# A change to a kernel

A Trainium2 kernel in Tile. Each change is traced through the code before it is run; then its result is given, and at the end why.

## The inputs

From the reference program:

~~~python
D_MODEL = 2048
BATCH = 1
SEQ = 512
DEPTH = 1
DEC_BATCH = 8
DEC_SEQ = 4
PAST_LEN = 2048
PAGE_SIZE = 128
A_HEADS = 8
A_KV_HEADS = 4
A_HEAD_DIM = 128
A_WIDTH = A_HEADS * A_HEAD_DIM
A_KV_WIDTH = A_KV_HEADS * A_HEAD_DIM
IDX_HEADS = 16
IDX_DIM = 64
TOPK_MAX = 256
Q_BLOCK = 128
ROPE_THETA = 10000.0
CHUNK = 128
B_GROUPS = 8
B_GROUP_DIM = 128
B_WIDTH = B_GROUPS * B_GROUP_DIM
N_MEM = 256
M_HEADS = 4
M_HEAD_DIM = 256
M_WIDTH = M_HEADS * M_HEAD_DIM
EPS = 1e-6
SPLIT_SIZES = (A_WIDTH, A_KV_WIDTH, A_KV_WIDTH, IDX_HEADS * IDX_DIM, IDX_DIM, IDX_HEADS, A_WIDTH,
               B_WIDTH, B_WIDTH, B_WIDTH,
               M_WIDTH, M_WIDTH,
               D_MODEL, D_MODEL, D_MODEL)
D_IN = sum(SPLIT_SIZES)
kernel_name = "hybrid_dsa_chunkmlp_memxattn_step"
_gather_rows = jax.vmap(lambda rows, idx: rows[idx])
_first_inputs = setup_inputs
_narrow_inputs = setup_inputs
~~~

The reference program's inputs, by name, type and shape:

~~~text
x_prompt: float32 [1, 512, 2048]
x_sample: float32 [8, 4, 2048]
cache_k: float32 [160, 128, 4, 128]
cache_v: float32 [160, 128, 4, 128]
cache_kidx: float32 [160, 128, 64]
cache_mem_k: float32 [8, 256, 4, 256]
cache_mem_v: float32 [8, 256, 4, 256]
page_table: int32 [8, 16]
mem_prompt: float32 [1, 256, 2048]
g_pre: float32 [2048]
w_in: float32 [2048, 15440]
g_q: float32 [128]
g_k: float32 [128]
g_mq: float32 [256]
g_mk: float32 [256]
g_mem: float32 [2048]
w_mem_kv: float32 [2048, 2048]
g_sgu: float32 [1024]
w_s: float32 [8, 128, 128]
b_s: float32 [8, 128]
w_pa: float32 [1024, 2048]
w_pb: float32 [1024, 2048]
w_pc: float32 [1024, 2048]
w_out: float32 [2048, 2048]
~~~

## The kernel

This version passes the check below. Parts that the changes do not touch are left out, as marked.

~~~python
from collections import deque
from contextlib import ExitStack
import concourse.bass as bass
import concourse.tile as tile
from concourse import mybir
from concourse._compat import with_exitstack
F32 = mybir.dt.float32
F32R = mybir.dt.float32r
BF16 = mybir.dt.bfloat16
I32 = mybir.dt.int32
U32 = mybir.dt.uint32
AF = mybir.ActivationFunctionType
OP = mybir.AluOpType
AX = mybir.AxisListType
PSUM = bass.MemoryType.PSUM
DRAM = bass.MemoryType.DRAM
D = 2048
KT = 16
TP = 512
NS = 32
T = TP + NS
TH = T // 2
EPS = 1e-6
MASKED = -2.0e38
TAKEN = -3.0e38
SA = 128.0 ** -0.5
SC = 256.0 ** -0.5
PW = 512
NRAW = 6
NW = 4
# ... lines 31 to 36 stand in the diff
C_AG, C_BU, C_BV, C_BG, C_CQ, C_CG, C_RA, C_RB, C_RC = (
    3152, 4176, 5200, 6224, 7248, 8272, 9296, 11344, 13392)
class Engine:
    def __init__(self, flow, engine, key):
        self.flow, self.engine, self.key = flow, engine, key
    def __getattr__(self, op):
        f = getattr(self.engine, op)
        def call(*args, **kwargs):
            r = f(*args, **kwargs)
            self.flow.enter(self.key, op, args, kwargs)
            return r
        return call
class Flow:
# ... lines 50 to 56 stand in the diff
        seen = self.tags.setdefault(tn.tag, [])
        n = bufs or tn.bufs or tn.tag_meta.bufs
        if len(seen) >= n:
            self.ready[tn.name] = self.used.get(seen[-n], 0.0)
        seen.append(tn.name)
        return ap
    def sooner(self, a, b, margin):
        now = self.t["pe"]
        return max(self.t[a], now) + margin <= max(self.t[b], now)
    def due(self, *aps):
        return max(self.ready.get(a.tensor.name, 0.0) for a in aps) + SLACK
    def enter(self, key, op, args, kwargs):
        aps = []
        for x in list(args) + list(kwargs.values()):
            if isinstance(x, bass.AP):
                aps.append(x)
            elif isinstance(x, bass.IndirectOffsetOnAxis):
                aps.append(x.ap)
        out = kwargs.get("out", args[0] if args else None)
        outs = [a for a in (out, kwargs.get("accum_out")) if isinstance(a, bass.AP)]
        ins = [a for a in aps if not any(a is o for o in outs)]
# ... lines 78 to 88 stand in the diff
        for a in ins:
            m = 1
            for d in a.shape[1:]:
                m *= d
            if key != "pe":
                n = max(n, m)
        if key == "pe":
            if op == "transpose":
                c = 0.109
            elif ins[0].dtype == F32R:
                c = n / 2400 + 0.003 if n >= 192 or ins[0].shape[-1] <= 32 else 0.213
            else:
                c = max(n / 600, 0.213) / (4 if kwargs.get("tile_position") else 1)
        elif "dma" in op:
            size = 4 * n * out.shape[0]
            self.t[key] = start + (1.1 if key == "pool" else 0.1)
            start += 1.7 if key == "pool" else 1.0
            self.t["dma"] = max(start, self.t["dma"]) + size / 360e3
            end = self.t["dma"] + 1.0
            for a in aps:
                self.used[a.tensor.name] = max(self.used.get(a.tensor.name, 0.0), end)
            for a in outs:
                self.ready[a.tensor.name] = end
                self.by[a.tensor.name] = "dma"
            return
        elif key == "act":
            c = n / 1200 + (0.19 if "accum_out" in kwargs else 0.09)
            func = args[2] if op == "activation" else None
            if func in (AF.Exp, AF.Sigmoid) and func != self.table:
# ... lines 118 to 124 stand in the diff
        end = start + c
        self.log(key, op, start, end)
        self.t[key] = end
        for a in aps:
            self.used[a.tensor.name] = max(self.used.get(a.tensor.name, 0.0), end)
# ... lines 130 to 135 stand in the diff
        w = s[1]
        return w is None or (w() if callable(w) else w <= self.t["pe"] + 0.05)
    def _step(self, s):
        try:
            s[1] = next(s[0])
            return True
        except StopIteration:
            return False
    def run(self, main, side):
        side = [[g, None] for g in side]
        main = [main, None]
        while main or side:
            moved = False
            for s in list(side):
                n = 0
                while n < 6 and self._awake(s):
# ... lines 152 to 168 left out
def decoder_step(
    ctx: ExitStack, tc: tile.TileContext,
    x_prompt, x_sample, cache_k, cache_v, cache_kidx, cache_mem_k, cache_mem_v, page_table,
    mem_prompt, g_pre, w_in, g_q, g_k, g_mq, g_mk, g_mem, w_mem_kv, g_sgu, w_s, b_s,
# ... lines 173 to 175 left out
):
    nc = tc.nc
    flow = Flow()
    V, S, G, PE, SP = (Engine(flow, e, k) for e, k in (
        (nc.vector, "dve"), (nc.scalar, "act"), (nc.gpsimd, "pool"), (nc.tensor, "pe"), (nc.sync, "sp")))
    due = flow.due
    xp = x_prompt.rearrange("b s d -> (b s) d")
    xs = x_sample.rearrange("b t d -> (b t) d")
    mem = mem_prompt.rearrange("b s d -> (b s) d")
    yp = y_prompt.rearrange("b s d -> (b s) d")
    ys = y_sample.rearrange("b t d -> (b t) d")
    consts = ctx.enter_context(tc.tile_pool(name="consts", bufs=1))
# ... lines 188 to 190 left out
    zp = ctx.enter_context(tc.tile_pool(name="zp", bufs=2, space=PSUM))
    sp = ctx.enter_context(tc.tile_pool(name="sp", bufs=1, space=PSUM))
    dram = ctx.enter_context(tc.tile_pool(name="dram", bufs=1, space=DRAM))
# ... lines 194 to 208 left out
    oa_d = scratch("oa_d", [1024, T])
    oc_d = scratch("oc_d", [1024, T])
    ga_d = scratch("ga_d", [1024, T])
    gb_d = scratch("gb_d", [1024, T])
    gc_d = scratch("gc_d", [1024, T])
# ... lines 214 to 217 left out
    def sm(shape, name, dt=F32, bufs=None):
        return flow.tile(small, shape, dt, name, bufs=bufs)
    def psum_tile(tag):
        return flow.tile(sp, [128, 512], F32, tag, bufs=2 if tag == "pa" else 1)
    def psum(tag):
        t = psum_tile(tag)
        yield due(t)
        return t
    def bcast(dst, src_ap, n, parts=128):
        SP.dma_start(dst, bass.AP(tensor=src_ap.tensor, offset=src_ap.offset, ap=[[0, parts], [1, n]]))
    ident = consts.tile([128, 128], F32, name="ident")
    warm = consts.tile([128, 1], F32, name="warm")
    G.memset(warm, 0.0)
    S.activation(warm, warm, AF.Identity, scale=1.0)
    G.memset(ident, 0.0)
    G.affine_select(out=ident, in_=ident, pattern=[[-1, 128]], compare_op=OP.not_equal,
                    fill=1.0, base=0, channel_multiplier=1)
    junks = deque(consts.tile([128, 256], BF16, name="junk_v%d" % i) for i in range(4))
# ... lines 236 to 245 stand in the diff
        v, i, y, t = (sm([128, 8], name + x, dt, bufs=2)[:p, :w]
                      for x, dt in (("v", F32), ("i", I32), ("y", F32), ("t", F32)))
        V.tensor_scalar(v, ss, 1.0 / n, EPS, op0=OP.mult, op1=OP.add)
        V.tensor_scalar(i, v.bitcast(I32), 1, None, op0=OP.logical_shift_right)
        V.tensor_scalar(i, i, -1.0, 1597463007.0, op0=OP.mult, op1=OP.add)
        cur = i.bitcast(F32)
        for _ in range(3):
            V.tensor_mul(t, cur, cur)
# ... lines 254 to 257 left out
    def split_from(hi, lo, src):
        S.copy(hi, src)
        V.tensor_sub(lo, src, hi)
    def mm3(out, a, b, start=True, stop=True):
        PE.matmul(out, a[0], b[0], start=start, stop=False)
        PE.matmul(out, a[0], b[1], start=False, stop=False)
        PE.matmul(out, a[1], b[0], start=False, stop=stop)
    def tr(out, in_):
        p = in_.shape[0]
        PE.transpose(out, in_, ident[:p, :p])
# ... lines 268 to 270 left out
    class Weights:
# ... lines 272 to 284 left out
        def stream(self):
            i = 0
            while i < len(self.parts):
                while self.loaded < min(i + NRAW, len(self.parts)):
# ... lines 289 to 293 left out
                pool = ep if i < len(mem_units) * 16 and i % 2 else wp
                hi, lo = (flow.tile(pool, [128, PW], F32R, x, bufs=4)[:, :n] for x in ("whi", "wlo"))
                S.copy(hi, raw)
                (G if flow.sooner("pool", "dve", PM) else V).tensor_sub(lo, raw, hi)
# ... lines 298 to 318 left out
    def columns(w, c0, m, kts, rhs, done, cond=None):
# ... lines 320 to 322 left out
        def emit(z, h, hl):
            for kk in range(n):
                kt = h * n + kk
                xh, xl = rhs(kt)
                for wt, xt in ((0, 0), (0, 1), (1, 0)):
                    for a in range(2):
                        PE.matmul(z[:m, a, :TH], hl[wt][:, kk, :], (xh, xl)[xt][:, a * TH:(a + 1) * TH],
                                  start=(kt == 0 and wt + xt == 0), stop=(kt == kts - 1 and wt == 1))
                if kk % 2 == 1:
                    yield
# ... lines 333 to 338 stand in the diff
    gB = ep.tile([128, D], F32, name="gB")
    flags = {}
    def have(*names):
        return lambda: all(n in flags for n in names)
    def xin():
        return flow.tile(ep, [128, D], F32, "xin", bufs=2)
    def sumsq_rows(src, n, p):
        jk = flow.tile(ep, [128, D], BF16, "junk", bufs=1)
        ss = sm([128, 1], "ss")
        S.activation(jk[:p], src, AF.Square, accum_out=ss[:p])
        return ss[:p]
    def early_stream():
        rows = []
        for t in range(2):
            mt = xin()
            for q in range(2):
                cs = slice(q * 1024, (q + 1) * 1024)
                SP.dma_start(mt[:, cs], mem[t * 128:(t + 1) * 128, cs])
            rows.append(mt)
        for _ in range(NRAW):
# ... lines 359 to 362 left out
        yield due(grows)
        tr(gps[:, :18], grows)
        V.tensor_copy(gT, gps[:, :18])
        tags = ("pa", "pa", "pp", "ps")
        n = 0
        for q in range(4):
            for t in range(2):
                yield due(rows[t])
                tp = yield from psum(tags[n % 4])
                n += 1
                for kk in range(4):
                    kt = q * 4 + kk
                    tr(tp[:, kk * 128:(kk + 1) * 128], rows[t][:, kt * 128:(kt + 1) * 128])
                yield due(tp)
                for m in range(2):
                    for kk in range(4):
# ... lines 379 to 382 left out
                        if m == 0:
                            S.activation(hi, src, AF.Identity, scale=gcol)
                        else:
                            V.scalar_tensor_tensor(lo, src, gcol, hi, op0=OP.mult, op1=OP.subtract)
            flags["mem%d" % q] = 1
        for t in range(2):
            ss = sumsq_rows(rows[t], D, 128)
            flags["memrs%d" % t] = rsqrt(ss, D, 128, 1, "mrs%d" % t)
        flags["mem"] = 1
# ... lines 392 to 409 left out
        for t in range(5):
# ... lines 411 to 413 left out
            for q in range(4):
                yield due(xt)
                tp = yield from psum(tags[n % 4])
                n += 1
                for kk in range(4):
                    kt = q * 4 + kk
                    tr(tp[:, kk * 128:kk * 128 + p], xt[:p, kt * 128:(kt + 1) * 128])
                yield due(tp)
                src = tp.rearrange("p (k t) -> p k t", k=4)[:, :, :p]
                split_from(hT[0][:, q * 4:q * 4 + 4, t * 128:t * 128 + p],
                           hT[1][:, q * 4:q * 4 + 4, t * 128:t * 128 + p], src)
            fetch(t + 2)
        flags["h"] = 1
    def h_rhs(kt):
        return hT[0][:, kt, :], hT[1][:, kt, :]
    def mem_unit(c):
# ... lines 430 to 432 left out
        def emit(z, h, hl):
            for kk in range(n):
                kt = h * n + kk
                while "mem%d" % (kt // 4) not in flags:
                    yield have("mem%d" % (kt // 4))
# ... lines 438 to 441 left out
        def done(z):
            mos = []
            for t in range(2):
                mo = flow.tile(ep, [128, 512], F32, "mo", bufs=3)
                S.activation(mo, z[:, t, :], AF.Identity, scale=flags["memrs%d" % t])
                mos.append(mo)
            for t in range(2):
                mo = mos[t]
                if c < 2:
                    ss = sm([128, 2], "ss2")
# ... lines 452 to 465 left out
        return Unit(parts, emit, done, after=have("mem"))
# ... lines 467 to 471 left out
    def keep_z(job, m=128):
        def done(z):
            zc = flow.tile(mpool["z"], [128, T], F32, "zc", bufs=NZ)
            S.copy(halves(zc[:m]), z[:m])
            live[0] += 1
            jobs.append(job(zc))
        return done
    def r_done(n, f):
        def done(z):
            sg = flow.tile(mpool["r"], [128, T], F32, "rz", bufs=1)
            S.activation(halves(sg), z, AF.Sigmoid)
            SP.dma_start(r_d[n][f * 128:(f + 1) * 128, :], sg)
        return done
    def in_unit(c0, job, m=128):
        return columns(w_in, c0, m, KT, h_rhs, keep_z(job, m), zfree)
    r_units = deque(columns(w_in, c0 + f * 128, 128, KT, h_rhs, r_done(n, f))
                    for n, c0 in (("b", C_RB), ("c", C_RC), ("a", C_RA)) for f in range(KT))
    mem_units = [mem_unit(c) for c in range(4)]
    in_units = []
    JOB = {}
    def late(name, *a):
        return lambda zc: JOB[name](zc, *a)
    def with_r(unit, n=1):
        in_units.append(unit)
        for _ in range(n):
            if r_units:
                in_units.append(r_units.popleft())
    first = in_unit(C_AQI, late("qi", 0))
    first.cond = lambda: zfree() and "h" in flags
    in_units.append(first)
    for m in range(1, 8):
        in_units.append(in_unit(C_AQI + m * 128, late("qi", m)))
    in_units.append(in_unit(C_AKI, late("ki"), 80))
    for g in range(4):
        in_units.append(in_unit(C_AK + g * 128, late("k", g)))
        with_r(in_unit(C_AV + g * 128, late("v", g)))
        in_units.append(in_unit(C_AQ + 2 * g * 128, late("q", 2 * g)))
        with_r(in_unit(C_AQ + (2 * g + 1) * 128, late("q", 2 * g + 1)))
    for g in range(8):
        with_r(in_unit(C_BV + g * 128, late("bv", g)), g % 2)
# ... lines 512 to 522 stand in the diff
        in_units.append(in_unit(C_AG + f * 128, late("gate", f, oa_d, ga_d, "oa")))
    tail_units = []
    while r_units:
        (in_units if len(r_units) > 3 else tail_units).append(r_units.popleft())
    o_parts = {}
    mT = []
    mstate = {}
    def o_rhs(n):
        return lambda k: o_parts[n, k]
    def merge_done(n, f):
        def done(z):
            mstate["evac"](n, f, z)
        return done
    merge_units = []
    for n, w in (("b", w_pb), ("c", w_pc), ("a", w_pa)):
        for f in range(KT):
            u = columns(w, f * 128, 128, 8, o_rhs(n), merge_done(n, f))
            u.cond = (lambda n: lambda: (n, 7) in o_parts)(n)
            merge_units.append(u)
    out_units = [columns(w_out, f * 128, 128, KT, lambda k: (mT[0][:, k, :], mT[1][:, k, :]),
                         (lambda f: lambda z: mstate["out"](f, z))(f)) for f in range(KT)]
    weights.add(mem_units + in_units + tail_units + merge_units + out_units)
    wstream = weights.stream()
    class Until:
        def __init__(self, gen):
            self.gen, self.wait, self.over = gen, None, False
        def phase(self, limit):
            while not self.over and not limit():
# ... lines 551 to 566 left out
    flow.run(phase_main(mem_units, "mem"), [early_stream(), ws.phase(lambda: "mem" in ended)])
    early.close()
    side = ExitStack()
    def pool(name):
        return side.enter_context(tc.tile_pool(name=name, bufs=1))
# ... lines 572 to 575 left out
        return flow.tile(tpool, [128, T], dt, name, tag="tp", bufs=4)
    def KK(name="kk", dt=F32R, n=512):
        return flow.tile(kpool, [128, T], dt, name, tag="kk", bufs=8)[:, :n]
    def PT(name="pt", dt=F32):
        return flow.tile(apool, [128, 512], dt, name, tag="pt", bufs=4)
    def PH(name="ph", dt=F32R):
        return flow.tile(apool, [128, 512], dt, name, tag="ph", bufs=4)
# ... lines 583 to 590 left out
    def v4(ap, a=4):
        return ap[:, :512].rearrange("p (a b) -> p a b", a=a)
# ... lines 593 to 610 left out
    def rope_rows(src, blk, cos, sin, p):
        sw = TP_("sw")
        for b in range(p // blk):
            o, i = b * blk, (b ^ 1) * blk
            S.copy(sw[o:o + blk], src[i:i + blk])
        V.tensor_mul(src[:p], src[:p], cos[:p])
        G.tensor_mul(sw[:p], sw[:p], sin[:p])
        yield due(sw)
        V.tensor_add(src[:p], src[:p], sw[:p])
    def sample_tr(src, n=128):
        tp = yield from psum("pp")
        tr(tp[:NS, :n], src[:n, TP:])
        yield due(tp)
        o = sm([NS, 128], "orow2", bufs=3)
        S.copy(o[:, :n], tp[:NS, :n])
        yield due(o)
        return o[:, :n]
    def prompt_tr(src, n=128):
        tp = yield from psum("pp")
        for t in range(4):
            tr(tp[:, t * n:(t + 1) * n], src[:n, t * 128:(t + 1) * 128])
        yield due(tp)
        return tp[:, :4 * n].rearrange("p (t c) -> p t c", t=4)
    def job_qi(zc, m):
# ... lines 635 to 639 left out
        if m == 7:
            flags["qi"] = 1
    def job_ki(zc):
        yield due(zc)
        wi = TP_("wi")
        S.activation(wi[:16], zc[64:80], AF.Identity, scale=0.03125)
        yield from rope_rows(zc, 32, tab["cosi"], tab["sini"], 64)
        V.tensor_copy(zc[64:128], zc[:64])
        split_from(kih, kil, zc)
        tp = yield from psum("pp")
        for t in range(4):
            tr(tp[:, t * 16:(t + 1) * 16], wi[:16, t * 128:(t + 1) * 128])
        tr(tp[:NS, 64:80], wi[:16, TP:])
# ... lines 653 to 658 left out
        tp = yield from prompt_tr(zc, 64)
        o = TP_("orow")
        ov = o[:, :256].rearrange("p (t c) -> p t c", t=4)
        S.copy(ov, tp)
# ... lines 663 to 667 left out
    def rope_table(g):
# ... lines 669 to 672 left out
        gb = sm([128, 128], "gb128", bufs=1)
        bcast(gb, g, 128)
        yield due(cs, gb)
        for k, (i, o) in enumerate(((0, 0), (1, 64), (0, 64), (1, 0))):
            V.tensor_mul(t[:, k], cs[:, i], gb[:, None, o:o + 64].to_broadcast([128, 4, 64]))
        return t
    def norm_rope(zc, tb):
        tp = yield from prompt_tr(zc)
        y = v4(TP_("y"))
        S.copy(y, tp)
        ss = sm([128, 4], "ss4", bufs=2)
        for t in range(4):
            S.activation(junk_a, y[:, t, :], AF.Square, accum_out=ss[:, t:t + 1])
# ... lines 686 to 689 left out
        o, u = v4(TP_("yo")), v4(TP_("yu"))
        V.tensor_mul(o[:, :, :64], y[:, :, :64], tb[:, 0])
        V.tensor_mul(u[:, :, :64], y[:, :, 64:], tb[:, 1])
        G.tensor_mul(u[:, :, 64:], y[:, :, :64], tb[:, 3])
# ... lines 694 to 712 left out
    def job_v(zc, g):
# ... lines 714 to 717 left out
        tp = yield from prompt_tr(zc)
        live[0] -= 1
        o = v4(TP_("vrow"))
        S.copy(o, tp)
# ... lines 722 to 724 left out
    def job_q(zc, h):
# ... lines 726 to 731 left out
        if h % 2:
            flags["kvq%d" % (h // 2)] = 1
    def job_cq(zc, h, dt):
# ... lines 735 to 737 left out
        tp = yield from prompt_tr(zc)
        for t in range(4):
            S.activation(junk_a, tp[:, t, :], AF.Square, accum_out=ssc[dt][:, t:t + 1])
        SP.dma_start(cq_d[(2 * h + dt) * 128:(2 * h + dt + 1) * 128, :], zc[:, :TP])
        live[0] -= 1
        if dt:
            ss = sm([128, 4], "ssc", bufs=1)
# ... lines 745 to 747 left out
            flags["cq%d" % h] = 1
    ssc = [K1([128, 4], "ssc%d" % i) for i in range(2)]
    def job_bv(zc, g):
        yield due(zc)
        gc = slice(g * 128, (g + 1) * 128)
        o2 = yield from sample_tr(zc)
        SP.dma_start(bv_d[TP:, gc], o2)
        S.activation(junk_a[:NS], o2, AF.Square, accum_out=ssq[:NS, 4, g:g + 1])
        tp = yield from prompt_tr(zc)
        live[0] -= 1
        o = v4(TP_("bvrow"))
        S.copy(o, tp)
        for t in range(4):
            S.activation(junk_a, o[:, t, :], AF.Square, accum_out=ssq[:, t, g:g + 1])
        yield due(o)
        SP.dma_start(bvd[:, :, gc], o)
        if g == 7:
            flags["bv"] = 1
    mix = {}
    def job_bu(zc, g):
        yield due(zc)
        yield have("mix%d" % g)
# ... lines 770 to 773 left out
    def silu_times(zc, o, dst):
        sg = TP_("sg")
        S.activation(sg, zc, AF.Sigmoid)
        V.tensor_mul(o, o, zc)
        yield due(sg)
        V.tensor_mul(o, o, sg)
        live[0] -= 1
        yield due(o)
        SP.dma_start(dst, o)
    def job_bg(zc, g):
        yield due(zc)
        yield from silu_times(zc, mix[g], gb_d[g * 128:(g + 1) * 128, :])
        flags["bg%d" % g] = 1
    def job_gate(zc, f, o_d, g_d, ready):
        yield have(ready)
        o = TP_("ol")
        rows = slice(f * 128, (f + 1) * 128)
        SP.dma_start(o, o_d[rows, :])
        yield due(zc, o)
        yield from silu_times(zc, o, g_d[rows, :])
    JOB.update(qi=job_qi, ki=job_ki, k=job_k, v=job_v, q=job_q, cq=job_cq, bv=job_bv, bu=job_bu, bg=job_bg,
               gate=job_gate)
    def post_stream():
        t = RP("itab")
        for i, n in enumerate(("cosi", "sini")):
            tab[n] = t[:, i * T:(i + 1) * T]
            SP.dma_start(tab[n], rope_tab_i[i])
        while True:
# ... lines 802 to 804 left out
            yield from jobs.popleft()
    rope_tab_i = rope_tab.rearrange("a t c -> a (t c)")[:2].rearrange("a (p t) -> a p t", p=128)
    def page_rows():
        ptb = sm([128, 8], "ptb", I32, 1)
        for b in range(8):
            SP.dma_start(ptb[:, b:b + 1], bass.AP(tensor=page_table.tensor, offset=page_table.offset + 16 * b,
                                                  ap=[[1, 16], [0, 8], [1, 1]]))
        yield due(ptb)
        pio = sm([128, 1], "pio", I32, 1)
        G.iota(pio, pattern=[[0, 1]], base=0, channel_multiplier=1)
        V.tensor_scalar(pio, pio, 7, None, op0=OP.bitwise_and)
        piof = sm([128, 1], "piof", bufs=1)
        V.tensor_scalar(piof, pio, 4.0, None, op0=OP.mult)
        ptf = sm([128, 8], "ptf", bufs=1)
        V.tensor_scalar(ptf, ptb, 32.0, piof, op0=OP.mult, op1=OP.add)
        idx = sm([128, 4, 8], "kgi", U32, 1)
# ... lines 821 to 824 left out
    def sample_index():
# ... lines 826 to 829 left out
        def fetch(n):
            if n < len(order):
                c, pr = order[n]
                kg = TS("kg")
                for e in range(2):
                    G.indirect_dma_start(out=kg[:, e * 256:(e + 1) * 256], out_offset=None, in_=kidx_rows,
# ... lines 836 to 838 left out
        wz = sm([128, 4, NS], "wz", bufs=1)
        G.memset(wz, 1.0)
        G.affine_select(out=wz, in_=wz, pattern=[[128, 4], [-16, NS]], compare_op=OP.is_ge, fill=0.0,
                        base=0, channel_multiplier=1)
        G.affine_select(out=wz, in_=wz, pattern=[[-128, 4], [16, NS]], compare_op=OP.is_ge, fill=0.0,
                        base=15, channel_multiplier=-1)
        nb = sm([NS, NS], "nb", bufs=1)
        G.memset(nb, 0.0)
        G.affine_select(out=nb, in_=nb, pattern=[[-4, 8], [-1, 4]], compare_op=OP.is_ge, fill=MASKED,
                        base=0, channel_multiplier=1)
        G.affine_select(out=nb, in_=nb, pattern=[[4, 8], [0, 4]], compare_op=OP.is_ge, fill=MASKED,
                        base=3, channel_multiplier=-1)
        for n in range(4):
            fetch(n)
        yield have("qi", "ki")
        qs0 = PT("qs0").rearrange("p (j t) -> p j t", j=16)
        for e in range(2):
            SP.dma_start(qs0[e * 64:(e + 1) * 64], qsv[:, :, TP:])
        wcol = sm([128, 4], "wcol", bufs=1)
# ... lines 858 to 860 left out
        for hf in range(2):
            ph = slice(hf * 64, hf * 64 + 64)
            for bq in range(2):
                qz = v4(PT("qz"))
# ... lines 865 to 868 left out
                pair = v4(KK()), v4(KK())
                split_from(pair[0], pair[1], qz)
# ... lines 871 to 873 left out
        V.tensor_mul(wz, wz, wcol[:, :, None].to_broadcast([128, 4, NS]))
        split_from(wzh, wzl, wz)
        scv = sc[:, :2048].rearrange("q (p c s r) -> q c r s p", c=4, s=2, r=2)
        def weigh(acc, dots, n, pr):
            rh, rl = PH("rh")[:, :n], PH("rl")[:, :n]
            S.activation(rh, dots, AF.Relu)
# ... lines 880 to 882 left out
        for n, (c, pr) in enumerate(order):
            if pr == 0:
                acc = yield from psum("ps")
            kg = got.pop(n)
            yield due(kg)
            tp = yield from psum("pa")
            for s in range(4):
                tr(tp[:, s * 128:(s + 1) * 128], kg[:, s * 128:(s + 1) * 128])
            yield due(tp)
            fetch(n + 4)
            kh, kl = PH("kh"), PH("kl")
            split_from(kh, kl, tp)
            yield due(kl)
            dots = yield from psum("pa")
# ... lines 897 to 903 left out
            if pr == 3:
                yield due(acc)
                for r in range(2):
                    S.copy(scv[:, c, r], acc[:NS, r * 256:(r + 1) * 256].rearrange("q (s p) -> q s p", s=2))
        acc = yield from psum("ps")
        for pr in range(4):
            dots = yield from psum("pa")
# ... lines 911 to 918 left out
    def prompt_index():
        G.memset(selb[0], 0.0)
        G.affine_select(out=selb[0], in_=selb[0], pattern=[[-1, 128]], compare_op=OP.is_ge, fill=-1e30,
                        base=0, channel_multiplier=1)
# ... lines 923 to 932 left out
        for n, (blk, j0) in enumerate(order):
# ... lines 934 to 960 left out
            if j0 == 12:
                G.affine_select(out=acc[:, blk * 128:], in_=acc[:, blk * 128:], pattern=[[-1, 128]],
                                compare_op=OP.is_ge, fill=MASKED, base=0, channel_multiplier=1)
# ... lines 964 to 988 left out
        S.activation(p_ap, p_ap, AF.Exp, bias=nm, scale=scale, accum_out=s_)
        ri = sm([128, 1], "ri")
        V.reciprocal(ri, s_)
        V.tensor_scalar(p_ap, p_ap, ri, None, op0=OP.mult)
    def attend(g):
        yield have("kvq%d" % g, "sel1", "sel2", "sel3")
        raws = []
        for d, c in ((k_d, g), (q_d, 2 * g), (q_d, 2 * g + 1), (v_d, g)):
            raw = v4(PT("araw"))
            SP.dma_start(raw, rows4(d)[:, :, c * 128:(c + 1) * 128])
            raws.append(raw)
        parts = []
        for raw in raws:
            yield due(raw)
            if raw is not raws[3]:
                tp = yield from psum("pa")
                for t in range(4):
                    tr(tp[:, t * 128:(t + 1) * 128], raw[:, t, :])
                yield due(tp)
                raw = v4(tp)
            hl = KK(), KK()
            split_from(v4(hl[0]), v4(hl[1]), raw)
            parts.append(hl)
        kk, qq, vv = parts[0], parts[1:3], parts[3]
        yield due(vv[1])
        for blk in range(4):
# ... lines 1015 to 1017 left out
            for r in range(2):
                s = yield from psum("pa")
                mm3(s[:, :nk], [x[:, cols] for x in qq[r]], [x[:, :nk] for x in kk])
                ss.append(s)
            pts = []
            for r in range(2):
                yield due(ss[r])
                pt = PT()
                mx = sm([128, 1], "mx")
                V.tensor_tensor_reduce(pt[:, :nk], ss[r][:, :nk], selb[blk], 1.0, TAKEN, OP.add, OP.max, mx)
                softmax_rows(pt[:, :nk], mx, SA)
                pts.append(pt)
            yield due(*pts)
            pT = {}
            for k0 in range(0, blk + 1, 2):
                n = min(2, blk + 1 - k0)
                tp = yield from psum("pa")
                for kb in range(n):
                    for r in range(2):
                        tr(tp[:, kb * 256 + r * 128:kb * 256 + (r + 1) * 128],
                           pts[r][:, (k0 + kb) * 128:(k0 + kb + 1) * 128])
                yield due(tp)
                ph, pl = PH(), PH()
                split_from(ph[:, :n * 256], pl[:, :n * 256], tp[:, :n * 256])
# ... lines 1042 to 1044 left out
            o = yield from psum("pa")
# ... lines 1046 to 1050 left out
            S.copy(ot, o[:, :256])
            yield due(ot)
            SP.dma_start(oa_d.rearrange("(h d) t -> d h t", d=128)[:, 2 * g:2 * g + 2, cols],
                         ot.rearrange("p (r q) -> p r q", r=2))
        flags["att%d" % g] = 1
    def mem_attend(h):
        raws = []
        for d in (mk_d, mv_d):
            raw = PT("mraw")
            SP.dma_start(raw.rearrange("p (t c) -> p t c", t=2),
                         d.rearrange("(t p) c -> p t c", p=128)[:, :, h * 256:(h + 1) * 256])
            raws.append(raw)
        yield have("cq%d" % h)
        cqr = PT("cqraw"), PT("cqraw")
# ... lines 1065 to 1067 left out
        for dt in range(2):
# ... lines 1069 to 1071 left out
            S.activation(hl[0], cqr[dt], AF.Identity, scale=gcol)
            V.scalar_tensor_tensor(hl[1], cqr[dt], gcol, hl[0], op0=OP.mult, op1=OP.subtract)
            cq.append(hl)
        yield due(*raws)
        tp = yield from psum("pa")
        for dt in range(2):
            for t in range(2):
                tr(tp[:, (dt * 2 + t) * 128:(dt * 2 + t + 1) * 128],
                   raws[0][:, t * 256 + dt * 128:t * 256 + (dt + 1) * 128])
        mv = KK(), KK()
        split_from(mv[0], mv[1], raws[1])
        yield due(tp)
        mk = KK(), KK()
        split_from(mk[0], mk[1], tp)
        yield due(mk[1], cq[1][1])
        for b2 in range(2):
            s = yield from psum("pa")
# ... lines 1089 to 1094 left out
            pt = PT()
            S.copy(pt, s)
            mx = sm([128, 2], "mx2", bufs=2)
# ... lines 1098 to 1102 left out
            tp = yield from psum("pa")
            for mt in range(2):
                for bb in range(2):
                    tr(tp[:, mt * 256 + bb * 128:mt * 256 + (bb + 1) * 128],
                       pt[:, bb * 256 + mt * 128:bb * 256 + (mt + 1) * 128])
            yield due(tp)
            ph, pl = PH(), PH()
            split_from(ph, pl, tp)
            yield due(pl)
            o = yield from psum("pa")
            for dt in range(2):
                for mt in range(2):
                    mm3(o[:, dt * 256:(dt + 1) * 256],
                        [x[:, mt * 256 + dt * 128:mt * 256 + (dt + 1) * 128] for x in mv],
                        [x[:, mt * 256:(mt + 1) * 256] for x in (ph, pl)], start=mt == 0, stop=mt == 1)
            yield due(o)
            ots = OT(), OT()
            for dt in range(2):
                S.copy(ots[dt], o[:, dt * 256:(dt + 1) * 256])
            yield due(*ots)
            for dt in range(2):
                SP.dma_start(oc_d[(2 * h + dt) * 128:(2 * h + dt + 1) * 128, b2 * 256:(b2 + 1) * 256], ots[dt])
        flags["mem%d" % h] = 1
    def mixing():
        gs_b, bs_b = (RP(n)[:, :1024].rearrange("p (g c) -> p g c", g=8) for n in ("gs_b", "bs_b"))
        bcast(gs_b.rearrange("p g c -> p (g c)"), g_sgu, 1024)
        bcast(bs_b.rearrange("p g c -> p (g c)"), b_s, 1024)
        vrs = sm([128, 8], "vrs", bufs=1)
        yield have("bv")
        yield due(ssq)
        for p, t0, t1 in ((128, 0, 4), (NS, 4, 5)):
            ss = sm([128, 4], "ssb", bufs=1)
# ... lines 1135 to 1186 stand in the diff
                         bs_b[:, g, None, :].to_broadcast([128, 4, 128]))
            V.tensor_add(out[:, 512:].rearrange("p (n q) -> p n q", n=8),
                         s2[:, :NS].rearrange("p (n q) -> p n q", n=8),
                         bs_b[:, g, None, :4].to_broadcast([128, 8, 4]))
            mix[g] = out
            flags["mix%d" % g] = 1
# ... lines 1193 to 1203 stand in the diff
        for r in range(32):
            m8 = sm([NS, 8], "m8s", bufs=2)
            V.max(out=m8, in_=sc)
            yield idle(A1)
            V.max_index(out=sidx[:, r * 8:(r + 1) * 8], in_max=m8, in_values=sc)
            yield idle(A1)
            V.match_replace(out=sc, in_to_replace=m8, in_values=sc, imm_value=TAKEN)
            yield idle(A1)
        s6 = [t[:NS, i * 256:(i + 1) * 256] for t in (TS("loc"), TS("loc"), TS("loc")) for i in range(2)]
        pgf, off, row, eq, pgu = s6[0], s6[1], s6[2], s6[3], s6[4].bitcast(U32)
        V.tensor_scalar(pgu, sidx, 7, None, op0=OP.logical_shift_right)
        V.tensor_scalar(sidx, sidx, 127, None, op0=OP.bitwise_and)
        V.tensor_copy(pgf, pgu)
        V.tensor_copy(off, sidx)
        ptq = sm([NS, 16], "ptq", I32, 1)
        SP.dma_start(ptq, bass.AP(tensor=page_table.tensor, offset=page_table.offset, ap=[[16, 8], [0, 4], [1, 16]]))
        yield due(ptq)
        ptqf = sm([NS, 16], "ptqf", bufs=1)
# ... lines 1222 to 1227 left out
        V.scalar_tensor_tensor(row, row, 128.0, off, op0=OP.mult, op1=OP.add)
        V.tensor_scalar(eq, pgf, 16.0, -1e30, op0=OP.is_equal, op1=OP.mult)
        for dst, rw in ((gidx, row), (smask, eq)):
            yield due(rw)
            tp = yield from psum("ps")
            for h in range(2):
                tr(tp[:, h * NS:(h + 1) * NS], rw[:, h * 128:(h + 1) * 128])
            yield due(tp)
            V.tensor_copy(dst, tp[:, :2 * NS].rearrange("p (h i) -> p h i", h=2))
        add = sm([NS, 4], "add4", bufs=1)
        V.tensor_scalar(add, sc[:, 2048:2052], -2.5e38, -1e30, op0=OP.is_gt, op1=OP.mult)
        nm = sm([NS, NS], "nm32", bufs=1)
        V.tensor_copy(nm.rearrange("p (b t) -> p b t", b=8), add[:, None, :].to_broadcast([NS, 8, 4]))
        G.affine_select(out=nm, in_=nm, pattern=[[-4, 8], [0, 4]], compare_op=OP.is_ge, fill=-1e30,
                        base=0, channel_multiplier=1)
        G.affine_select(out=nm, in_=nm, pattern=[[4, 8], [0, 4]], compare_op=OP.is_ge, fill=-1e30,
                        base=3, channel_multiplier=-1)
        yield due(nm)
        SP.dma_start(nm_d, nm)
        for gq in range(2):
            src = nm_d[gq * 16:(gq + 1) * 16, :]
            SP.dma_start(nmask[:, gq, :], bass.AP(tensor=src.tensor, offset=src.offset, ap=[[NS, 16], [0, 8], [1, NS]]))
    class Gathers:
# ... lines 1251 to 1253 left out
        def fetch(self, n):
            while self.next < min(n + self.ahead, 2 * NS):
                k = self.next
                self.tiles[k] = t = TS(self.name)
                G.indirect_dma_start(out=t, out_offset=None, in_=self.cache,
                                     in_offset=bass.IndirectOffsetOnAxis(ap=gidx[:, k % 2, k // 2:k // 2 + 1], axis=0))
                self.next += 1
    def sample_norm(src_d, heads, hd, g, dsts, rope, then=None):
# ... lines 1262 to 1264 left out
        for c in range(0, heads, per):
# ... lines 1266 to 1269 left out
            ss = sm([NS, 4], "sns", bufs=1)[:, :per]
# ... lines 1271 to 1277 left out
            if rope:
# ... lines 1279 to 1281 left out
                ct, st = (rope[:, i, None, :].to_broadcast([NS, 4, 64]) for i in range(2))
# ... lines 1283 to 1289 left out
            if then:
                tp = yield from psum("ps")
                for h in range(per):
                    tr(tp[:, h * NS:(h + 1) * NS], o[:, h * hd:(h + 1) * hd])
# ... lines 1294 to 1297 left out
    def sample_softmax(src, groups, scale, dst, new=None, new_dst=None):
        for gq in range(groups):
            yield due(src)
            tp = yield from psum("ps")
            for h in range(2):
                tr(tp[:, h * 128:(h + 1) * 128], src[:, h, gq * 128:(gq + 1) * 128])
# ... lines 1304 to 1308 left out
            mx = sm([128, 1], "mx")
# ... lines 1310 to 1312 left out
            tp = yield from psum("ps")
            if new is not None:
                tr(tp[:NS, 256:384], pt[:, 256:])
            for h in range(2):
                tr(tp[:, h * 128:(h + 1) * 128], pt[:, h * 128:(h + 1) * 128])
# ... lines 1318 to 1323 left out
    def out_features(o, pick):
        oc = TS("oc")
        S.copy(oc, o)
        yield due(oc)
        tp = yield from psum("ps")
# ... lines 1329 to 1334 left out
    def sample_work():
# ... lines 1336 to 1346 left out
        tp = yield from psum("ps")
# ... lines 1348 to 1394 left out
        vn = TS("vnew")[:NS]
# ... lines 1396 to 1539 left out
        for n, g_d in (("b", gb_d), ("c", gc_d), ("a", ga_d)):
# ... lines 1541 to 1595 left out
def kernel(**inputs):
# ... lines 1597 to 1603 left out
    for name in _INS + ['rope_tab']:
        a = _rope_tables() if name == 'rope_tab' else _np.ascontiguousarray(inputs[name])
        arrays[f"in_{name}_dram"] = a
        args.append(nc.dram_tensor(f"in_{name}_dram", a.shape, _mybir.dt.from_np(a.dtype), kind="ExternalInput").ap())
    for i, (shape, dtype) in enumerate(_OUTS):
        dt = _mybir.dt.from_np(_np.dtype(dtype))
        args.append(nc.dram_tensor(f"out_{i}_dram", shape, dt, kind="ExternalOutput").ap())
# ... lines 1611 to 1614 left out
~~~

## The check

Each version is built for the chip and then run in the instruction-level simulator with its race detector on. The run must end, and the outputs must be finite and agree with the reference within bounds. A version can fail by a data race, a semaphore race, a deadlock, NaN or inf, wrong values, a read of memory that it has not written, or a refusal by the build. The simulator fills memory that was never written with NaN and refuses most reads of bytes that still belong to an earlier tile. Tile gives a tile its slot at its first write; tiles of one tag take their slots in the order in which the code first writes them, while other ready work may be reordered; a deadlock over slots is found when the kernel is built. The race detector takes semaphore waits and drains, with what follows from them, as order. Queue order serves between TensorE's matmuls and transposes, except in the row-tile case below; on another engine it does not order a compute instruction's write after an earlier compute instruction's read, whatever the distance. It also counts as data races, when nothing orders them, two engines on one PSUM bank and 32-partition quadrant, reads included; two matmuls from different row tiles of one tiling mode into one bank and quadrant; and two Pool instructions in which different Q7 cores both read or both write the same 16 partitions, the cores being counted from each operand's start partition. A wait on an engine's compute instruction covers its earlier compute instructions. Most reads of SBUF or PSUM bytes last written under another tensor's name are refused, padding included.

## Change 1, to the kernel above

~~~diff
--- before.py
+++ after.py
@@ -31,6 +31,7 @@
 NZ = 3
 NG = 5
 SLACK = 0.1
+R1, R2 = 8, 0
 PM = 0.5
 A1, A2, A3 = 4.0, 1.0, 4.0
 C_AQ, C_AK, C_AV, C_AQI, C_AKI = 0, 1024, 1536, 2048, 3072
@@ -50,7 +51,7 @@
     def __init__(self):
         self.t = dict.fromkeys(("pe", "act", "dve", "pool", "sp", "dma"), 0.0)
         self.ready, self.used, self.by, self.tags = {}, {}, {}, {}
-        self.table = None
+        self.table, self.last = None, {}
     def tile(self, pool, shape, dt, name, tag=None, bufs=None):
         ap = pool.tile(shape, dt, name=name, tag=tag or name, bufs=bufs)
         tn = ap.tensor
@@ -78,11 +79,17 @@
         start = self.t[key]
         for a in ins:
             n = a.tensor.name
-            start = max(start, self.ready.get(n, 0.0) + (0.13 if key == "dve" or self.by.get(n) != key else 0.0))
+            start = max(start, self.ready.get(n, 0.0) + (0.13 if self.by.get(n) != key else 0.0))
         for a in outs:
             n = a.tensor.name
             if self.by.get(n) != key:
                 start = max(start, self.ready.get(n, 0.0))
+        if key == "dve":
+            spots = [(a.tensor.name, a.offset) for a in outs]
+            for x in spots + [(a.tensor.name, a.offset) for a in ins]:
+                start = max(start, self.last.get((x, 0), 0.0) + 0.13)
+            for x in spots:
+                start = max(start, self.last.get((x, 1), 0.0) + 0.13)
         n = 1
         for d in out.shape[1:]:
             n *= d
@@ -118,7 +125,7 @@
                 self.table = func
                 c += 1.28
         elif key == "dve":
-            fast = op in ("tensor_copy", "tensor_scalar") and ins and ins[0].space != PSUM
+            fast = op in ("tensor_copy", "tensor_scalar") and len(ins) == 1 and ins[0].space != PSUM
             c = n * (0.00052 if fast else 0.00104) * (6 if op == "reciprocal" else 1) + 0.065
         else:
             c = n * 0.0024 + 0.1
@@ -130,6 +137,11 @@
         for a in outs:
             self.ready[a.tensor.name] = end
             self.by[a.tensor.name] = key
+        if key == "dve":
+            for a in outs:
+                self.last[(a.tensor.name, a.offset), 0] = end
+            for a in ins:
+                self.last[(a.tensor.name, a.offset), 1] = end
     def log(self, *what):
         pass
     def _awake(self, s):
@@ -236,10 +248,7 @@
     def junk(p, n):
         junks.rotate()
         return junks[0][:p, :n]
-    junk_a = consts.tile([128, 128], F32, name="junk_a")
-    grows = consts.tile([18, 128], F32, name="grows")
-    SP.dma_start(grows[0:16], g_mem.rearrange("(k p) -> k p", p=128))
-    SP.dma_start(grows[16:18], g_mq.rearrange("(k p) -> k p", p=128))
+    junk_a = consts.tile([128, 128], BF16, name="junk_a")
     gT = consts.tile([128, 18], F32, name="gT")
     GMQ = 16
     def rsqrt(ss, n, p, w, name="rsq"):
@@ -333,6 +342,9 @@
         return Unit(parts, emit, lambda z: done(z[:, :, :TH]), cond)
     early = ExitStack()
     ep = early.enter_context(tc.tile_pool(name="early", bufs=1))
+    grows = ep.tile([18, 128], F32, name="grows")
+    SP.dma_start(grows[0:16], g_mem.rearrange("(k p) -> k p", p=128))
+    SP.dma_start(grows[16:18], g_mq.rearrange("(k p) -> k p", p=128))
     memT = [ep.tile([128, KT, 256], F32R, name="memT%d" % i) for i in range(2)]
     hT = [flow.tile(big, [128, KT, T], F32R, "x35") for i in range(2)]
     gmk_b = ep.tile([128, 256], F32, name="gmk_b")
@@ -512,11 +524,13 @@
     for h in range(4):
         for dt in range(2):
             with_r(in_unit(C_CQ + (2 * h + dt) * 128, late("cq", h, dt)), dt)
-    while len(r_units) > 3:
+    for _ in range(R1):
         in_units.append(r_units.popleft())
     for g in range(8):
         in_units.append(in_unit(C_BU + g * 128, late("bu", g)))
-        in_units.append(in_unit(C_BG + g * 128, late("bg", g)))
+        with_r(in_unit(C_BG + g * 128, late("bg", g)), R2)
+    while len(r_units) > 3:
+        in_units.append(r_units.popleft())
     for f in range(8):
         in_units.append(in_unit(C_CG + f * 128, late("gate", f, oc_d, gc_d, "oc")))
     for f in range(8):
@@ -1135,52 +1149,59 @@
             V.tensor_reduce(ss[:p, :t1 - t0], ssq[:p, t0:t1, :], axis=AX.X, op=OP.add)
             V.tensor_copy(vrs[:p, t0:t1], rsqrt(ss[:p, :t1 - t0], 1024, p, t1 - t0))
         cvs = chunk_v_sample.rearrange("b t g d -> (b t) (g d)")
+        spread = sm([4, 8, 4], "spread", bufs=1)
+        V.tensor_copy(spread, ident[:4, None, :4].to_broadcast([4, 8, 4]))
+        own = sm([NS, 8, 4], "own", bufs=1)
+        G.memset(own, 1.0)
+        G.affine_select(out=own, in_=own, pattern=[[-4, 8], [0, 4]], compare_op=OP.is_ge, fill=0.0,
+                        base=0, channel_multiplier=1)
+        G.affine_select(out=own, in_=own, pattern=[[4, 8], [0, 4]], compare_op=OP.is_ge, fill=0.0,
+                        base=3, channel_multiplier=-1)
         got = {}
         def fetch(g):
             if g < 8:
                 gc = slice(g * 128, (g + 1) * 128)
-                vr, v2, wt = v4(PT("vr")), sm([NS, 128], "v2", bufs=2), PT("wt")
+                vr, v2, wt = v4(PT("vr")), sm([NS, 128], "v2", bufs=2), PT("wt")[:, :128]
                 SP.dma_start(vr, bvd[:, :, gc])
                 SP.dma_start(v2, bv_d[TP:, gc])
-                SP.dma_start(wt[:, :128], w_s[g])
+                SP.dma_start(wt, w_s[g])
                 got[g] = vr, v2, wt
         fetch(0)
         for g in range(8):
             gc = slice(g * 128, (g + 1) * 128)
             vr, v2, wt = got.pop(g)
             yield due(vr, v2, wt, gs_b, bs_b)
+            G.affine_select(out=wt, in_=wt, pattern=[[-1, 128]], compare_op=OP.is_ge, fill=0.0,
+                            base=0, channel_multiplier=1)
             fetch(g + 1)
-            tp = yield from psum("pa")
-            tr(tp[:, :128], wt[:, :128])
             for t in range(4):
                 V.scalar_tensor_tensor(vr[:, t, :], vr[:, t, :], vrs[:, t:t + 1], gs_b[:, g, :],
                                        op0=OP.mult, op1=OP.mult)
             V.scalar_tensor_tensor(v2, v2, vrs[:NS, 4:5], gs_b[:NS, g, :], op0=OP.mult, op1=OP.mult)
-            yield due(tp)
-            S.copy(wt[:, :128], tp[:, :128])
-            G.affine_select(out=wt[:, :128], in_=wt[:, :128], pattern=[[1, 128]], compare_op=OP.is_ge, fill=0.0,
-                            base=0, channel_multiplier=-1)
-            G.memset(wt[:NS, 128:160], 0.0)
-            SP.dma_start(cvs[:, gc], v2)
-            yield due(wt)
-            for b in range(8):
-                SP.dma_start(wt[b * 4:b * 4 + 4, 128 + b * 4:128 + b * 4 + 4], wt[:4, :4])
             vn = v4(PH("vnh")), v4(PH("vnl"))
             split_from(vn[0], vn[1], vr)
             vns = [sm([NS, 128], "vns%d" % i, F32R, 2) for i in range(2)]
             split_from(vns[0], vns[1], v2)
+            SP.dma_start(cvs[:, gc], v2)
             yield due(wt)
-            wh = PH("wh")
-            split_from(wh[:, :128], wh[:, 128:256], wt[:, :128])
-            split_from(wh[:NS, 256:288], wh[:NS, 288:320], wt[:NS, 128:160])
-            yield due(wh)
+            tp = yield from psum("pa")
+            tr(tp[:, :128], wt)
+            yield due(tp)
+            wh, w4 = PH("wh"), sm([4, 4], "w4", bufs=2)
+            S.copy(w4, tp[:4, :4])
+            split_from(wh[:, :128], wh[:, 128:256], tp[:, :128])
+            yield due(w4)
+            s2 = yield from psum("pa")
+            PE.matmul(s2[:NS, 64:68], spread.rearrange("p b q -> p (b q)"), w4, start=True, stop=True)
+            yield due(s2)
+            ws4 = sm([NS, 8, 4], "ws4", bufs=2)
+            V.tensor_mul(ws4, s2[:NS, None, 64:68].to_broadcast([NS, 8, 4]), own)
+            split_from(wh[:NS, 256:288], wh[:NS, 288:320], ws4.rearrange("p b q -> p (b q)"))
+            yield due(wh, vn[1])
             s = yield from psum("pa")
             for t in range(4):
                 mm3(s[:, t * 128:(t + 1) * 128], [x[:, t, :] for x in vn], (wh[:, :128], wh[:, 128:256]))
-            s2 = yield from psum("pa")
             mm3(s2[:, :NS], vns, (wh[:NS, 256:288], wh[:NS, 288:320]))
-            if g >= 4:
-                yield have("bg%d" % (g - 4))
             yield due(s2)
             out = KK("mix", F32, T)
             V.tensor_add(out[:, :512].rearrange("p (n q) -> p n q", n=4), s.rearrange("p (n q) -> p n q", n=4),
@@ -1193,11 +1214,13 @@
     def att_stream():
         yield from sample_index()
         yield from prompt_index()
+        yield have("kvq3")
+        yield from mixing()
+        yield have("bg7")
         for g in range(4):
             yield from attend(g)
         for h in range(4):
             yield from mem_attend(h)
-        yield from mixing()
     def sample_choice():
         yield have("sidx")
         yield due(sc)
~~~

### Trace

1. The hunks in order.
- Constants `R1, R2 = 8, 0`.
- `Flow.__init__`: dictionary `last`.
- `enter`: DVE start times in the Python clock also look at `last`; `fast` needs one input; `last` is filled at the end.
- `junk_a` goes F32 to BF16; `grows` leaves `consts`.
- `grows` [18,128] and its two DMAs move to pool `ep`.
- Unit order: eight r units before BU/BG, `with_r(..., 0)`, the rest after.
- `mixing`: new `spread` [4,8,4], `own` [32,8,4], `w4`, `ws4`; mask before transpose; eight small DMAs replaced by one matmul into `s2[:NS, 64:68]`; wait on `bg(g-4)` removed; "pa" order becomes tp, s2, s.
- `att_stream`: `mixing` moves ahead of `attend`, between waits on `kvq3` and `bg7`.

2. The clock. Do the keys agree? Lookup uses `(x, 0)` with `x = (name, offset)`; the store is `self.last[(a.tensor.name, a.offset), 0]`, the same nested tuple. The values shape only when generators resume, and Tile places the semaphores. Closed.

3. `junk_a` in BF16. It is a discarded output of `S.activation(junk_a, ..., AF.Square, accum_out=ss...)`, whose accumulator tiles are F32. `sumsq_rows` already has this form with a BF16 `jk`. ScalarE computes in fp32 and the sum is a separate output, so the statistic keeps its precision.

4. `grows`. Who writes before the read? Two DMAs cover rows 0:16 and 16:18; the reader is `tr(gps[:, :18], grows)` in `early_stream` after `yield due(grows)`. `early.close()` follows `flow.run(phase_main(mem_units...), [early_stream(), ...])`. All 18 rows are written under this name, and later code uses `gT`.
Space: `consts` loses 512 + 256 bytes per partition and `ep` gains 512. New small tiles cost about 128 + 128 + 2×32 + 2×128 = 576 with padding. The early phase can grow by roughly 320 bytes and the late phase shrinks; the pool totals stand in omitted lines.

5. r units. There are 48. The g loop takes 8, the bv loop 4, the cq loop 4, leaving 32. Then 8 go, leaving 24; `with_r(.., 0)` takes none; the while loop takes 21, leaving 3. The tail loop sends those 3 to `tail_units`. Before, 29 went at once and 3 remained. No unit is lost; r units need no `zc`.

6. Python-level waiting. Can `mixing` wait for something behind it? It wants `kvq3` (last q unit, h=7) and `bv` (g=7), whose units all precede BU. `job_bu` 0 waits for `mix0` while up to NZ=3 `zc` tiles are held; `mixing` itself uses no `zc`, so it continues. `attend` then waits for `bg7`, whose units precede the CG and AG gates. Gate jobs wait for `oc`/`oa` after that, again without holding anything printed in `attend` or `mem_attend`. No cycle appears.

7. "kk" slots, eight. The removed line `yield have("bg%d" % (g - 4))` kept few `mix` tiles live. Now `mix` 0 to 7 may all be live: eight tiles, eight slots. First trip: mix0 takes a slot of `sample_index` or an older user, whose readers were issued earlier in the same stream. Trip 4: the fifth slot. Trip 7: the eighth, with no need of mix0's release. The ninth request is `attend(0)`'s `hl = KK(), KK()`, after `yield have("bg7")`. `job_bg` sets the flag after `silu_times` has issued `SP.dma_start(dst, o)`, and jobs leave the queue in order, so every last reader of every mix tile is already in the code. Does another stream take "kk" in between? Printed `sample_work` lines use `TS`; its omitted lines are not decided here.

8. "pt" and "ph". `fetch(0)` takes two of four pt slots; at g=0 `fetch(1)` takes the other two. At g=1, `fetch(2)` reuses vr0 and wt0, whose readers (the splits, the transpose) are behind. At g=7 fetch does nothing. ph gets vnh, vnl, wh per trip: three of four; trip 1's vnl reuses an older tile read by trip 0's matmuls. No later instruction is needed for a release.

9. "pa", two banks. Trip 0: tp in A, s2 in B, s needs A. Readers of tp are `S.copy(w4, tp[:4, :4])` and both halves of `split_from(wh[:, :128], ...)`, all issued before s is first written. Trip 1: tp needs a bank whose adds into `out` were issued at the end of trip 0. Good. s2 is written twice: the small matmul, the DVE read in `tensor_mul`, then `mm3(s2[:, :NS], ...)`. Does the second write overtake the read? mm3 consumes `wh[:NS, 256:288]`, computed from ws4, the product of that read. `start=True` clears bits over the bank, and by the Trainium skill's PSUM page only bits, not data; no group is open there. ACT and DVE reads of tp share a bank, and Tile serialises same-bank pairs of two engines within one tile.

10. Legality. `PE.matmul(s2[:NS, 64:68], spread..., w4)`: both F32, K=4, M=32, N=4, all from partition 0, one bank. `V.tensor_mul(ws4, s2..., own)` has one PSUM input, within the rule that VectorE may take at most one tensor from PSUM (the PSUM page of the Trainium skill). `own` and `wt` on Pool are SBUF, starting at partition 0. Every part of `spread`, `own`, `w4`, `ws4` that is read is written first; wh columns 256:320 are read only on partitions :NS, which are written.

11. Values. `wt` keeps row − column ≥ 0, so tp[s,t] is nonzero for t ≥ s, as the old mask gave after transposing. `spread[p,b,q]` is ident, so s2[4b+s, 64+t] = w4[s,t]. `own` is 1 where 0 ≤ p − 4b' ≤ 3; e.g. p=5 gives b'=1 only, p=31 gives b'=7. ws4[4b+s, b', t] is the block diagonal the eight DMAs made. Each sum has one nonzero term, so fp32 loses nothing that matters.

12. `gs_b`/`bs_b` come from `RP`, whose depth is omitted; `itab` is a printed user. `mixing` still comes after `kvq3`, so the q jobs have been issued by then, as before. `selb` is now read after `mixing`; its pool is not printed, so nothing is concluded.

13. Weighing. No fault is established. The riskiest new access is eight live `mix` tiles in eight "kk" slots ahead of `attend`; `yield have("bg7")` closes it on the printed lines. What remains is a deadlock from an unseen user of those pools, or a tight early pool. The forecast is a pass.

Verdict before the run: it passes the check (chance of passing: 80 in 100).

### Result

The version produced NaN or inf.

~~~text
NonfiniteError: oc_d_90 has 32768 nan elements, 47.05882352941176%
~~~

## Trying a fix

The message counts 32768 NaN in a read of `oc_d`; 47.0588 percent makes the read 69632 elements, one 128 x 544 row block as `job_gate` loads. The NaN are 128 x 256: one `b2` half that `mem_attend` had not written. Formerly `mixing` followed `mem_attend`, so `job_bg`, and the gate jobs queued behind it, came after all of `mem_attend`'s stores to `oc_d`. With `mixing` moved ahead, only `yield have(ready)` guards the load. What sets "oc" is left out; likely it tests "mem0" to "mem3", which `early_stream` has already set, or only the sample part. No printed wait ties the load to the prompt heads. A repair can make block f wait for head f // 2 under a name of its own. `job_gate` is the reader, so the wait belongs there; the "oa" side gets the matching "att" wait.

~~~diff
--- before.py
+++ after.py
@@ -800,5 +800,5 @@
         flags["bg%d" % g] = 1
     def job_gate(zc, f, o_d, g_d, ready):
-        yield have(ready)
+        yield have(ready, ("matt%d" if ready == "oc" else "att%d") % (f // 2))
         o = TP_("ol")
         rows = slice(f * 128, (f + 1) * 128)
@@ -1137,5 +1137,5 @@
             for dt in range(2):
                 SP.dma_start(oc_d[(2 * h + dt) * 128:(2 * h + dt + 1) * 128, b2 * 256:(b2 + 1) * 256], ots[dt])
-        flags["mem%d" % h] = 1
+        flags["matt%d" % h] = 1
     def mixing():
         gs_b, bs_b = (RP(n)[:, :1024].rearrange("p (g c) -> p g c", g=8) for n in ("gs_b", "bs_b"))
~~~

Each flag is set after the code has issued both halves of its head, so Tile sees the writes before the load and orders them. The gate jobs may now hold three `zc` tiles longer, but `attend` and `mem_attend` need only the q, k, v and cq jobs, which precede them, so no cycle shows. A left-out reader of "mem%d" still finds the early flags. The remaining risk is a second fault in left-out loads of `gc_d` or in shared pools. Chance of passing: 80 in 100.

The patched version passed the check.

The pass confirms that the missing order was the load in `job_gate` against the stores of `mem_attend`; it does not show what sets "oc", which the try guessed, and the patched version was not run on a chip. The patch cures the fault per head.

The "att%d" wait adds nothing: each "oa" gate queues behind the last "oc" gate, which waits for "matt3", set after `attend`. The forecast's "need only" is false: `attend` also waits for "sel1", "sel2" and "sel3", after `yield have("bg7")`. "Both halves of its head" fits only "matt%d": "att%d" is set after the four query blocks of a group of two heads.

## Why change 1 failed

Tile tracks dependencies in the order in which instructions are issued, so a read issued before its producer gets no wait. Something in the Python order, here a flag, must therefore hold the reader back until the last store that it needs has been issued.

The result would be wrong on a chip too, because the gate would multiply whatever the scratch held (not run).

The trace in hindsight. Step 6 went wrong. It reached "Gate jobs wait for `oc`/`oa` after that" and asked only whether anything could block for ever, never whether the data those gates read had been written. In effect it let "oc" and "oa" stand for finished attention. The printed code gave no support for this: `attend` and `mem_attend` set only "att%d" and "mem%d", no printed `have` waits for "att%d", and "mem%d" is already set in `early_stream`.

Step 1 recorded the move, and no step asked which DRAM reads relied on the old order. Step 13 therefore named the wrong riskiest access, the "kk" slots.

Step 2 is false where it says that the clock's values shape only when generators resume: in `stream`, `flow.sooner("pool", "dve", PM)` also uses them to choose Pool or VectorE for `tensor_sub(lo, raw, hi)`. The message does not point to that choice.

The recounts hold: 48 r units leave 32, then 24, then 3, and the small tiles add 576 bytes. The `oa_d` gates lost the same protection in this change, though the message does not show them failing.

To carry over. When a generator's stages are reordered, list every scratch tensor they write and check that each reader is still issued after the last store that it needs, by a flag or by an order that the new sequence keeps. Where a flag does this, check also that no other code sets its name before that store.
